# Two-layer adaptive-norm trunk with convolution, WKV recurrence and gated linear attention

A Trainium2 kernel in Tile, and a series of changes to it. Each change is traced through the code, then its result is given.

The kernel normalises and modulates 640 tokens of width 1024, split into high and low float32r parts, and multiplies them by streamed weight blocks on TensorE. Layer one runs eight `period` calls, each interleaving the sequential WKV chain of one head pair with dense products and, in all but the last, with convolution tiles and preparation for later pairs; layer two runs the gated linear attention. Most dense sums use the three PSUM banks of `psD`, small products and transposes use `psM` and `psC`, and ScalarE and VectorE evacuate them. Matmuls and transposes keep their program order on TensorE, while other ready work may be reordered by priority. Each tag has a fixed number of slots, and a tile's first write waits until an earlier tile's last access has freed a slot.

## The inputs

The reference program's inputs, by name, type and shape:

~~~text
x_prompt: float32 [1, 128, 1024]
x_sample: float32 [1, 512, 1024]
state_wkv: float32 [1, 1, 2, 16, 64, 64]
state_gla: float32 [1, 1, 2, 4, 128, 256]
c: float32 [1, 1024]
c_ctx: float32 [1024]
norm_g: float32 [2, 1024]
ada_w: float32 [2, 1024, 3072]
ada_b: float32 [2, 3072]
final_g: float32 [1024]
e_w_in: float32 [1, 1024, 8192]
e_w_out: float32 [1, 2048, 1024]
conv_w: float32 [1, 3, 1024]
wkv_w0: float32 [1, 2, 1024]
wkv_w1: float32 [1, 2, 1024, 64]
wkv_w2: float32 [1, 2, 64, 1024]
wkv_a0: float32 [1, 2, 1024]
wkv_a1: float32 [1, 2, 1024, 64]
wkv_a2: float32 [1, 2, 64, 1024]
wkv_k_k: float32 [1, 1024]
wkv_k_a: float32 [1, 1024]
wkv_r_k: float32 [1, 16, 64]
wkv_ln_w: float32 [1, 1024]
wkv_ln_b: float32 [1, 1024]
o_w_in: float32 [1, 1024, 3072]
o_w_out: float32 [1, 1024, 1024]
gla_gk1: float32 [1, 2, 1024, 16]
gla_gk2: float32 [1, 2, 16, 512]
gla_gk_b: float32 [1, 2, 512]
gla_g_norm: float32 [1, 256]
~~~

## The kernel

This version passes the check below. Parts that the changes do not touch are left out, as marked.

~~~python
import math
from contextlib import ExitStack
import concourse.bass as bass
import concourse.tile as tile
from concourse import mybir
from concourse._compat import with_exitstack
PR = {'NC0': 8,
 'CN': [[2, 1, 1], [1, 1, 1], [1, 1, 1], [1, 1, 1], [1, 1, 1], [1, 1, 1], [2, 2, 2]],
 'Q': 32,
 'plr': [0, 4],
 'pkk': [0, 2],
 'pkb': [3, 4],
 'pex': [4, 5, 6, 7, 8, 9, 10, 11],
 'ex0': [3, 4, 8, 9, 11, 13, 14, 15],
 'inv0': 16,
 'ib0': [44, 47],
 'lr0': [39, 47],
 'kk0': [38, 40],
 'pinv': 12,
 'pvr': 10,
 'pbo': [13, 14],
 'pkk1': [29, 31],
 'lr1': [0, 3],
 'ib': [44, 47],
 'pib': [30, 31],
 'plo': 5,
 'phi': 10,
 'psh': 1.0,
 'pinit': 30,
 'ex': [0, 1, 5, 7, 9, 11, 12, 13],
 'inv': 14,
 'vr': 26,
 'bo': [28, 30],
 'lr': [39, 47],
# ... lines 35 to 87 left out
 'ft7': [7, 14]}
F32 = mybir.dt.float32
F32R = mybir.dt.float32r
AF = mybir.ActivationFunctionType
ALU = mybir.AluOpType
AX = mybir.AxisListType
PSUM = bass.MemoryType.PSUM
P = 128
D = 1024
KT = 8
TOK = 640
WR = 3
HT = 320
NCH = 10
C = 64
B = 32
CW = math.exp(-0.5)
PCOLS = {}
# ... lines 106 to 111 left out
NPC = _off
CCOLS = {}
# ... lines 114 to 117 left out
NCC = _off
@with_exitstack
def tile_trunk(ctx, tc, A, O):
    nc = tc.nc
    V, S, G, T = nc.vector, nc.scalar, nc.gpsimd, nc.tensor
    CH, EV, SPL, PRE, FIN, BG = 0, 1000, 2000, 3000, 4000, 5000
    def mm(*a, **kw):
        tc.keep_in_program_order(T.matmul(*a, **kw))
    def tr(*a, **kw):
        tc.keep_in_program_order(T.transpose(*a, **kw))
    def E(i):
        return dict(V=V, G=G)[PR["en"][i]]
    ids = iter(range(10 ** 6))
    def prio(x):
        tc.cur_priority = int(x)
    cst = ctx.enter_context(tc.tile_pool(name="cst", bufs=1))
    wp = ctx.enter_context(tc.tile_pool(name="wp", bufs=1))
    hpool = ctx.enter_context(tc.tile_pool(name="hpool", bufs=1))
    psM = ctx.enter_context(tc.tile_pool(name="psM", bufs=2, space=PSUM))
    psD = ctx.enter_context(tc.tile_pool(name="psD", bufs=3, space=PSUM))
    e0 = ctx.enter_context(ExitStack())
    psC = e0.enter_context(tc.tile_pool(name="psC", bufs=1, space=PSUM))
    drp = ctx.enter_context(tc.tile_pool(name="drp", bufs=1, space=bass.MemoryType.DRAM))
    oT = drp.tile([2 * D, TOK], F32, name="oT")
    x1d = drp.tile([P, KT, TOK], F32, name="x1d")
    def pd(name):
        return psD.tile([P, 512], F32, tag="d", name=name)
    turn = [None]
    def pm(name):
        if turn[0] is not None:
            turn[0] += 1
            if turn[0] % 3 == 2:
                return psC.tile([P, 512], F32, tag="pbk", name=name)
        return psM.tile([P, 512], F32, tag="m", name=name)
    def evict(f):
        p = tc.cur_priority
        prio(min(EV, p))
        f()
        prio(p)
    prm = cst.tile([P, NPC], F32, name="prm")
    nc.sync.dma_start(prm, A["params"])
    con = cst.tile([P, NCC], F32, name="con")
    def cc(n, w, o=0):
        return con[:, CCOLS[n] + o:CCOLS[n] + o + w]
    def pc(n, i, w=1):
        return prm[:, PCOLS[n] + i:PCOLS[n] + i + w]
    ident = cc("id", 128)
    cf = cst.tile([P, 16], F32, name="cf")
    cth = cst.tile([P, 16], F32, name="cth")
# ... lines 167 to 169 left out
    mhalf = cst.tile([P, 20], F32, name="mhalf")
    G.memset(mhalf, -0.5)
    mcw = cst.tile([P, 1], F32, name="mcw")
    G.memset(mcw, -0.5 * CW)
    one = cst.tile([P, 1], F32, name="one")
    G.memset(one, 1.0)
    def rsqrt(x, n):
        G.tensor_tensor(x, x, mhalf[:, 0:n], op=ALU.pow)
    der = cst.tile([P, 80], F32, name="der")
    V.tensor_scalar(der[:, 0:32], pc("w0", 0, 32), 0.5, None, op0=ALU.mult)
    V.tensor_scalar(der[:, 32:40], pc("ka", 0, 8), 0.5, None, op0=ALU.mult)
    V.tensor_scalar(der[:, 40:48], pc("ka", 0, 8), -0.5, 1.0, op0=ALU.mult, op1=ALU.add)
    V.tensor_scalar(der[:, 48:72], pc("rk", 0, 24), 0.5, None, op0=ALU.mult)
    V.tensor_scalar(der[:, 72:80], pc("gn", 0, 8), 0.5, None, op0=ALU.mult)
    cwh = cst.tile([P, 24], F32, name="cwh")
    V.tensor_scalar(cwh, pc("convw", 0, 24), 0.5, None, op0=ALU.mult)
    mod = [cst.tile([P, 24, 2], F32, name=f"mod{l}") for l in range(2)]
    mul = [cst.tile([P, 8, 2], F32, name=f"mul{l}") for l in range(2)]
    def mod_bias(l, runs, ps, pin=lambda x: x):
        for (n, m, o) in runs:
            pin(V.tensor_tensor(mod[l][:, n:n + m], ps[:, 2 * o:2 * (o + m)].rearrange("p (a j) -> p a j", j=2),
                                pc("adab", l * 24 + n, m).unsqueeze(2).to_broadcast([P, m, 2]), op=ALU.add))
            if 8 <= n < 16:
                pin(V.scalar_tensor_tensor(mul[l][:, n - 8:n - 8 + m], mod[l][:, n:n + m], 1.0,
                                           pc("ng", l * 8 + n - 8, m).unsqueeze(2).to_broadcast([P, m, 2]), op0=ALU.add, op1=ALU.mult))
    def gemv_step(acc, w, kk, pin=lambda x: x):
        for j in range(2):
            c = cf[:, 2 * kk + j:2 * kk + j + 1]
# ... lines 198 to 202 left out
    def drain():
        while tiny:
            tiny.pop(0)()
    def mod_cols(b, acc):
        ps = []
        def col(i, j):
            if not ps:
                ps.append(pm(f"pmod{b}"))
            mm(ps[0][:, 2 * i + j:2 * i + j + 1], acc[j][:, P * i:P * i + P], one, start=True, stop=True)
            if i == 3 and j == 1:
                mod_bias(b // 6, ((4 * (b % 6), 4, 0),), ps[0])
        tiny.extend(lambda i=i, j=j: col(i, j) for i in range(4) for j in range(2))
    def sq_sum(acc, sq, k, e=G):
        if k:
            return e.tensor_tensor(acc, acc, sq, op=ALU.add)
        return e.tensor_copy(acc, sq)
    def norm_acc(pss, t0, t1, *sqs):
        for i, sq in enumerate(sqs):
            for t in range(t0, t1):
                mm(pss[:, t:t + 1], sq[:, (t - t0) * P:(t - t0 + 1) * P], one, start=i == 0 and t == t0, stop=i == len(sqs) - 1 and t == t1 - 1)
    def norm_rows(pss, pool, tag, name, t0, t1, p0, p1, bufs=1, pin=lambda x: x):
        n = t1 - t0
        rs = cst.tile([P, 5], F32, tag="rs", bufs=1, name="rs" + name)[:, 0:n]
        V.tensor_scalar(rs, pss[:, t0:t1], 1.0 / D, 1e-6, op0=ALU.mult, op1=ALU.add)
        G.tensor_tensor(rs, rs, mhalf[:, 0:n], op=ALU.pow)
        rb = pool.tile([P, 5, P], F32, tag=tag, bufs=bufs, name="rb" + name)[:, 0:n]
        pin(V.tensor_copy(rb, rs.unsqueeze(2).to_broadcast([P, n, P])))
# ... lines 230 to 233 left out
    GRP = ((128, 640, 1), (0, 128, 0))
    def modulate(x, k, l, rows, tmp, hh, hl, pin=lambda x: x, groups=GRP, by=V, part=None):
        for (a, b, j) in groups if part != 1 else ():
            m, sh, u = mul[l][:, k, j:j + 1], mod[l][:, k, j:j + 1], a - 128 * j
            pin(V.scalar_tensor_tensor(tmp[:, a:b], x[:, a:b], m, rows[1 - j][:, u:u + b - a], op0=ALU.mult, op1=ALU.mult))
            if by is V:
                S.activation(hh[:, k, a:b], tmp[:, a:b], AF.Identity, bias=sh)
            elif by is S:
                S.activation(tmp[:, a:b], tmp[:, a:b], AF.Identity, bias=sh)
            else:
                V.tensor_scalar(tmp[:, a:b], tmp[:, a:b], sh, None, op0=ALU.add)
        if part == 0:
            return
        if by is not V:
            u = slice(min(g[0] for g in groups), max(g[1] for g in groups))
            S.activation(hh[:, k, u], tmp[:, u], AF.Copy)
            G.tensor_tensor(hl[:, k, u], tmp[:, u], hh[:, k, u].bitcast(F32), op=ALU.subtract)
            return
        for (a, b, j) in groups:
            sh = mod[l][:, k, j:j + 1]
            pin(V.scalar_tensor_tensor(hl[:, k, a:b], tmp[:, a:b], sh, hh[:, k, a:b].bitcast(F32), op0=ALU.add, op1=ALU.subtract))
    H = {}
    def new_h():
        H["n"] = H.get("n", -1) + 1
        H["hi"] = hpool.tile([P, KT, TOK], F32R, tag="hi", name=f"hi{H['n']}")
        H["lo"] = hpool.tile([P, KT, TOK], F32R, tag="lo", name=f"lo{H['n']}")
    def split(pool, w, thi, tlo, bufs, name, le=G):
        hi = pool.tile(list(w.shape), F32R, tag=thi, bufs=bufs, name="hi_" + name)
        lo = pool.tile(list(w.shape), F32R, tag=tlo, bufs=bufs, name="lo_" + name)
# ... lines 263 to 267 left out
    def h_of(kk, t):
        return H["hi"][:, kk, t], H["lo"][:, kk, t]
    spl = [SPL]
    ahead = {}
    def weights(src, name, q, m=P):
        w = wp.tile([P, 2, m], F32, tag="wraw", bufs=WR, name=f"wr_{name}_{q}")
        nc.sync.dma_start(w, src[:, 2 * q:2 * q + 2])
        return split(wp, w, "whi", "wlo", 6, f"{name}_{q}")
    def dense(src, name, evac, mov=h_of, m=P, after=None, qs=(0, 1, 2, 3)):
# ... lines 277 to 283 left out
        pss_ = {}
        if mov is h_of:
            hh, hl = H["hi"], H["lo"]
            mov = lambda kk, t: (hh[:, kk, t], hl[:, kk, t])
        for (s, kk) in order:
            if kk == ks[0]:
# ... lines 290 to 308 left out
    CUTS = (slice(0, 384), slice(384, TOK))
    def dense_ko(blocks, ws, places):
        pr = tc.cur_priority
        ps = {}
        for kk in range(KT):
            for alloc, share in places:
                o = 0
                for (i, s) in share:
                    t = CUTS[s]
                    n = t.stop - t.start
                    if kk == 0:
                        if not o:
                            bank = alloc()
                        ps[i, s] = bank[:, o:o + n]
# ... lines 323 to 334 left out
    def dense_halves(blocks, mov=h_of):
        pr = tc.cur_priority
        ws = {}
        for s, qs in enumerate(((0, 1, 2, 3), (1, 2, 3, 0))):
            t = slice(s * HT, (s + 1) * HT)
            ps = [alloc(f"pd_{name}_{s}", s)[0:m, 0:HT] for (src, name, evac, m, alloc) in blocks]
            for i, q in enumerate(qs):
                if s == 0 or i == 3:
                    prio(SPL)
                    for (src, name, evac, m, alloc) in blocks:
                        w = wp.tile([P, 2, m], F32, tag="wraw", bufs=WR, name=f"wr_{name}_{q}_{s}")
# ... lines 346 to 360 left out
    def run(*gs):
        for g in gs:
            for _ in g:
                pass
    def evac_act(dst, func=AF.Copy, **kw):
        return lambda ps, t: S.activation(dst[:, t], ps, func, **kw)
    def p_lr(hp):
        w2h, w2l = {}, {}
        def load(i):
            w2 = wp.tile([P, 2, P], F32, tag="w2", name=f"w2_{hp}_{i}")
            nc.sync.dma_start(w2, A["w2"][hp, :, i])
            w2h[i] = wp.tile([P, 2, P], F32R, tag="w2h", bufs=2, name=f"w2h_{hp}_{i}")
            S.activation(w2h[i], w2, AF.Copy)
            return w2
        def low(i, w2):
            w2l[i] = wp.tile([P, 2, P], F32R, tag="w2l", name=f"w2l_{hp}_{i}")
            G.tensor_tensor(w2l[i], w2, w2h[i].bitcast(F32), op=ALU.subtract)
        low(1, load(1))
        raw0 = load(0)
        yield 0
        lw, ta = [], []
        for (lst, i, boff, tg) in ((ta, 1, 16, "ta"), (lw, 0, 0, "lw")):
            if not i:
                low(0, raw0)
                lwt = el.tile([P, 2, TOK], F32, tag="lw", name=f"lw{hp}")
            for d in range(2):
                o = et(f"{tg}{d}", f"{tg}{hp}_{d}") if i else lwt[:, d]
                b = der[:, boff + d * 8 + hp:boff + d * 8 + hp + 1]
                for s in range(2):
                    ps = pm(f"plr{hp}_{d}_{tg}_{s}")
                    t = slice(s * HT, (s + 1) * HT)
                    mm(ps[:, 0:HT], w2h[i][:, d], hlr[i, d][:, t], start=True, stop=False)
                    mm(ps[:, 0:HT], w2l[i][:, d], hlr[i, d][:, t], start=False, stop=True)
                    evict(lambda: S.activation(o[:, t], ps[:, 0:HT], AF.Tanh, scale=0.5, bias=b))
                    yield 270
                lst.append(o)
        for d in range(2):
            S.activation(lw[d], lw[d], AF.Identity, scale=-0.5 * CW, bias=mcw)
            for t in (slice(0, HT), slice(HT, TOK)):
                m, x = cc("sm", HT, d), lw[d][:, t]
                if d == 1:
                    m, x = m[:, ::-1], x[:, ::-1]
                V.tensor_tensor_scan(x, m, x, 0.0, op0=ALU.mult, op1=ALU.add)
        st[hp].update(lw=lw, ta=ta)
    new_h()
    ex = ctx.enter_context(ExitStack())
    xp = ex.enter_context(tc.tile_pool(name="xp", bufs=1))
    xT = xp.tile([P, KT, TOK], F32, name="xT")
    pss = psC.tile([P, 512], F32, tag="pa", name="pss0")
    def psc(tag, name):
        return psC.tile([P, 512], F32, tag=tag, name=name)
    hlr, fw = {}, {}
    FIRST = (A["w1"], A["a1"], A["ew"][40])
# ... lines 414 to 416 left out
    sqa = xp.tile([P, TOK], F32, name="sqa0")
    pin = tc.keep_in_program_order
    pgv, pmc, gw, r2 = {}, {}, {}, {}
    cfz = xp.tile([P, KT, 32], F32, name="cfz")
    G.memset(cfz, 0.0)
    G.tensor_copy(cfz[:, :, 0:2], cf.rearrange("p (k j) -> p k j", j=2))
    sel = xp.tile([P, 2], F32, name="sel")
    def load(g):
        for q in range(4):
            gw[g, q] = w = xp.tile([P, 2, 512], F32, tag="gw", bufs=12, name=f"gw{g}_{q}")
            pin(nc.sync.dma_start(w, A["ada0"][g, :, 2 * q:2 * q + 2]))
    def load_first(g):
        prio(SPL)
        for i, src in enumerate(FIRST):
            w = xp.tile([P, 2, P], F32, tag="fw", bufs=6, name=f"fw{g}_{i}")
# ... lines 432 to 434 left out
    def unit(g, i):
# ... lines 436 to 440 left out
        if i:
            prio(0)
            r2[g] = xp.tile([P, 512], F32, tag="r2", bufs=2, name=f"rows2_{g}")
            S.activation(r2[g], pgv[g], AF.Copy)
    def cols(g):
        pmc[g] = psc("pbk", f"pmodc{g}")
        for c in range(4):
            mm(pmc[g][:, 2 * c:2 * c + 2], r2[g][:, P * c:P * c + P], sel, start=True, stop=True)
    def rest(g):
        prio(0)
        mod_bias(0, ((8 + 2 * g, 2, 0), (2 * g, 2, 2)), pmc[g], pin)
        hf = [xp.tile([P, TOK], F32, tag="hf", bufs=2, name=f"hf{2 * g + i}") for i in range(2)]
# ... lines 453 to 455 left out
    def load_x():
        for q in range(4):
            pin(nc.sync.dma_start(xT[:, 2 * q:2 * q + 2], A["xT"][:, 2 * q:2 * q + 2]))
        pin(nc.sync.dma_start(con, A["consts"]))
    def squares():
        prio(0)
        for k in range(KT):
            sq = xp.tile([P, TOK], F32, tag="sq", bufs=2, name=f"sq{k}")
# ... lines 464 to 466 left out
    zero = xp.tile([P, 512], F32, name="zero")
# ... lines 468 to 473 left out
    V.tensor_copy(sel, cc("g4", 2))
    norm_acc(pss, 0, 5, sqa)
    rows = pm("prw00"), pm("prw01")
    nr = norm_rows(pss, xp, "rb", "0", 0, 5, *rows, pin=pin)
    next(nr)
    load(0)
    load_first(0)
# ... lines 481 to 483 left out
    cols(0)
    def dense_(n):
        for _ in range(n):
            next(first)
    n0, n1, n2, n3 = PR["su"]
    for g in range(4):
        rest(g)
        if g == 3:
# ... lines 492 to 494 left out
            lr0 = p_lr(0)
            next(lr0)
            prio(1)
            dense_(10)
            break
        load(g + 1)
        load_first(g + 1)
        dense_(n0)
        unit(g + 1, 0)
        dense_(n1)
        unit(g + 1, 1)
        dense_(n2)
        cols(g + 1)
        dense_(n3)
    ex.close()
    HS = (slice(0, 64), slice(64, 128))
    el = e0.enter_context(tc.tile_pool(name="el", bufs=1))
    wk = e0.enter_context(tc.tile_pool(name="wk", bufs=1))
    def et(tag, name, bufs=1):
        return el.tile([P, TOK], F32, tag=tag, bufs=bufs, name=name)
    def evac_lr(i, func):
        for d in range(2):
            hlr[i, d] = wk.tile([P, TOK], F32R, tag=f"hlr{i}{d}", name=f"hlr{i}{d}")
        def ev(ps, t):
            x = et(("cy", "cv")[i], f"hlr{i}_{t.start}")
            S.activation(x[:, t], ps, func)
            for d in range(2):
                R, Q = slice(64 * d, 64 * d + 64), slice(64 - 64 * d, 128 - 64 * d)
# ... lines 523 to 525 left out
    st, raws = {}, {}
    turn[0] = 0
    st[0] = dict(k=et("k", "k0"), ok="k")
    hlr.update({i: evac_lr(i, f) for i, f in enumerate((AF.Tanh, AF.Copy))})
    hlr[2] = evac_act(st[0]["k"])
    run(first)
    Ad, Td = (drp.tile([2, 2, 2, NCH, B, B], F32, name=n) for n in ("Ad", "Td"))
    gst = wk.tile([P, 20], F32, name="gst")
    def lanes_of(s):
        r = [(0, 0, 2 + s), (1, 1, 9 - s)]
        if s < 2:
            r.append((2, 0, s))
        elif s >= 6:
            r.append((2, 1, 7 - s))
        return r
    def conv_tile(j):
        b = {}
        def u():
            y0 = b["y"] = et("cy", f"cy{j}")
            yield from dense(A["ew"][j], f"u{j}", evac_act(y0))
        def gc():
            y0, cv = b["y"], et("cv", f"cv{j}")
            b["c"] = cv
            yield from dense(A["ew"][16 + j], f"gc{j}", lambda ps, t: V.tensor_tensor(y0[:, t], ps, y0[:, t], op=ALU.mult))
            w = [cwh[:, t * 8 + j:t * 8 + j + 1] for t in range(3)]
            S.activation(cv, y0, AF.Identity, scale=w[1])
# ... lines 552 to 557 left out
        def gb():
            cv = b["c"]
            yield from dense(A["ew"][8 + j], f"gb{j}", lambda ps, t: V.tensor_tensor(cv[:, t], ps, cv[:, t], op=ALU.mult))
        def zc():
            y0, cv = b["y"], b["c"]
# ... lines 563 to 571 left out
        return [u, gc, gb, zc]
    def p_k(hp):
        k = et("k", f"k{hp}")
        st.setdefault(hp, {})["k"] = k
        yield from dense(A["ew"][40 + hp], f"k{hp}", evac_act(k))
        st[hp]["ok"] = st[hp].get("ok", "") + "k"
    def p_r(hp):
        r = et("r", f"r{hp}")
        st[hp]["r"] = r
        yield from dense(A["ew"][32 + hp], f"r{hp}", evac_act(r))
        st[hp]["ok"] = st[hp].get("ok", "") + "r"
    def p_v(hp):
        v = et("v", f"v{hp}", 2)
        st[hp]["v"] = v
        yield from dense(A["ew"][48 + hp], f"v{hp}", evac_act(v))
        st[hp]["ok"] = st[hp].get("ok", "") + "v"
    def p_kk(hp):
        k = st[hp]["k"]
        kk = et("kk", f"kk{hp}")
        st[hp]["kk"] = kk
        for t in (slice(0, HT), slice(HT, TOK)):
            evict(lambda: S.activation(kk[:, t], k[:, t], AF.Square, scale=pc("kk", hp)))
        pss = []
        def sums(t):
            if not pss:
                pss.append(pm(f"pss{hp}"))
            mm(pss[0][:, 2 * t:2 * t + 2], kk[:, t * P:(t + 1) * P], cc("hs", 2), start=True, stop=True)
        tiny.extend(lambda t=t: sums(t) for t in range(5))
        yield 10
        drain()
        pss = pss[0]
        rn = el.tile([P, 10], F32, tag="rn", name=f"rn{hp}")
        V.tensor_scalar(rn, pss[:, 0:10], 1e-24, None, op0=ALU.max)
        rsqrt(rn, 10)
        rnb = et("gn", f"rnb{hp}")
        tc.keep_in_program_order(V.tensor_copy(rnb.rearrange("p (a x) -> p a x", x=64), rn.unsqueeze(2).to_broadcast([P, 10, 64])))
        st[hp]["rnb"] = rnb
        st[hp]["ok"] += "n"
        yield 10
    def p_kb(hp):
        k, kk, rnb = (st[hp][i] for i in ("k", "kk", "rnb"))
        for (t0, t1) in ((0, 3), (3, 5)):
            prb = pm(f"prb{hp}_{t0}")
            for t in range(t0, t1):
                tr(prb[:, (t - t0) * P:(t - t0 + 1) * P], rnb[:, t * P:(t + 1) * P], ident)
            u = slice(t0 * P, t1 * P)
            evict(lambda: V.scalar_tensor_tensor(kk[:, u], k[:, u], pc("kk", hp), prb[:, 0:(t1 - t0) * P], op0=ALU.mult, op1=ALU.mult))
            yield 300
    def v3(t, c0, c1):
        return t[:, c0 * C:c1 * C].rearrange("p (c x) -> p c x", x=C)
    def expand(hp, d, c0):
# ... lines 623 to 629 left out
        Pq = el.tile([P, HT], F32, tag="Pq", bufs=1, name="Pq" + nm)
        iP = el.tile([P, HT], F32, tag="iP", bufs=1, name="iP" + nm)
# ... lines 632 to 664 left out
    def pairs(hp, d, c0, m):
        q = st[hp]
        bk, ar = q["bk"][:, d, c0:c0 + m], q["ar"][:, d, c0:c0 + m]
        ps = [pm(f"pG{hp}_{d}_{c0}_{h}") for h in range(2)]
        for i in range(m):
            for h in range(2):
# ... lines 671 to 678 left out
    def expand_all(hp):
        q = st[hp]
        q["PC"] = wk.tile([P, 8, 3], F32, tag="PC", bufs=2, name=f"PC{hp}")
        q["ar"] = wk.tile([P, 2, NCH, 2, C], F32, tag="ar", bufs=2, name=f"ar{hp}")
        q["bk"] = wk.tile([P, 2, NCH, 2, C], F32, tag="bk", bufs=2, name=f"bk{hp}")
        q["G"] = [wk.tile([P, 2, NCH, 2 * C], F32, tag=f"G{h}", bufs=2, name=f"G{hp}_{h}") for h in range(2)]
# ... lines 685 to 700 left out
    def vrows(hp):
        q = st[hp]
        v = q["v"]
        assert "v" in q["ok"]
        q["V"] = wk.tile([P, NCH, 64], F32, tag="V", bufs=2, name=f"V{hp}")
        for (t0, t1) in ((0, 3), (3, 5)):
            ps = pm(f"pV{hp}_{t0}")
            for t in range(t0, t1):
                tr(ps[:, P * (t - t0):P * (t - t0) + P], v[:, t * P:(t + 1) * P], ident)
            pv = ps.rearrange("p (t h x) -> p t h x", t=4, h=2)
            def ev():
                for h in range(2):
                    for r in range(2):
                        S.activation(q["V"][HS[h], 2 * t0 + r:2 * t1:2], pv[HS[r], 0:t1 - t0, h], AF.Copy)
            evict(ev)
        q["ok"] += "w"
        yield 850
    def bonus(hp):
        q = st[hp]
        ta, r, v = q["ta"], q["r"], q["v"]
        E(7).tensor_tensor(ta[0], ta[0], ta[1], op=ALU.add)
        E(8).tensor_tensor(r, ta[0], r, op=ALU.mult)
        rkb = el.tile([P, P], F32, tag="iP", name=f"rkb{hp}")
        V.tensor_scalar(rkb.rearrange("p (h x) -> p h x", h=2), cc("hs", 2).unsqueeze(2).to_broadcast([P, 2, 64]), der[:, 48 + hp:49 + hp], None, op0=ALU.mult)
        bz = v
        for s in range(2):
            t = slice(s * HT, (s + 1) * HT)
            pb = pm(f"pbn{hp}_{s}")
            mm(pb[:, 0:HT], rkb, r[:, t], start=True, stop=True)
            evict(lambda: V.tensor_tensor(bz[:, t], pb[:, 0:HT], v[:, t], op=ALU.mult))
            yield 540
        q["bz"] = bz
        q["ok"] += "b"
    def inv_a(hp):
        Gt = st[hp]["G"]
        At = el.tile([80, 2 * TOK], F32, tag="lw", name=f"Ai{hp}")
        Ai, At = At[:, 0:B * B].rearrange("p (a b) -> p a b", b=B), At[:, B * B:]
        nc.sync.dma_start(Ai, Ad.rearrange("d b h c j t -> (d b h c) j t"))
        for i in range(1, B - 1):
            n = B - 1 - i
            tt = At[:, 0:n * i].rearrange("p (a b) -> p a b", b=n)
            V.tensor_tensor(tt, Ai[:, 0:i, i:i + 1].to_broadcast([80, i, n]),
                            Ai[:, i:i + 1, i + 1:].to_broadcast([80, i, n]), op=ALU.mult)
            V.tensor_tensor(Ai[:, 0:i, i + 1:], Ai[:, 0:i, i + 1:], tt, op=ALU.add)
        af = Ai.rearrange("p a b -> p (a b)")
        V.memset(af[:, 0:B * B:B + 1], 1.0)
        nc.sync.dma_start(Td.rearrange("d b h c j t -> (d b h c) j t"), Ai)
        for b in range(2):
            for d in range(2):
                for h in range(2):
                    r = 64 * (1 - h) + B * b
                    nc.sync.dma_start(Gt[h][r:r + B, d, :, C + B * b:C + B * b + B], Td[d, b, h].rearrange("c j t -> j c t"))
        st[hp]["ok"] += "i"
        yield 0
    def inv_b(hp):
        Gt = st[hp]["G"]
        R1, R2 = [[slice(64 * (1 - h) + B * b, 64 * (1 - h) + B * b + B) for h in range(2)] for b in range(2)]
        oac = st[hp]["oac"] = wk.tile([P, NCH, 64], F32, tag="oac", bufs=2, name=f"oac{hp}")
        T = oac.rearrange("p a x -> p (a x)").rearrange("p (c x) -> p c x", x=B)
        for h in range(2):
            for d in range(2):
                V.transpose(T[R1[h], NCH * d:NCH * d + NCH], Gt[h][R1[h], d, :, C:C + B])
        for j in range(2):
            pss = [pm(f"pT{hp}_{2 * j + d}")[:, 0:NCH * B].rearrange("p (c x) -> p c x", x=B) for d in range(2)]
            for d in range(2):
                for c in range(NCH):
                    for h in range(2):
                        if j == 0:
                            mm(pss[d][R2[h], c], Gt[h][R1[h], d, c, C + B:], T[R1[h], NCH * d + c], start=True, stop=True)
                        else:
                            mm(pss[d][R1[h], c], T[R2[h], NCH * d + c], Gt[h][R2[h], d, c, C + B:], start=True, stop=True)
            def ev():
                for d in range(2):
                    for h in range(2):
                        if j == 0:
                            S.activation(T[R2[h], NCH * d:NCH * d + NCH], pss[d][R2[h]], AF.Copy)
                        else:
                            S.activation(Gt[h][R1[h], d, :, C + B:], pss[d][R1[h]], AF.Copy)
            evict(ev)
            yield 1000
    def chain_init(hp):
        X = el.tile([P, HT], F32, tag="Pq", name=f"X{hp}_i")[:, 0:192].rearrange("p (l x) -> p l x", l=3)
        nc.sync.dma_start(X[:, 0:2], A["swkv"][hp])
        G.memset(X[:, 2], 0.0)
        st[hp]["X"] = X
        yield 0
    def bk_start(hp, s, ta):
# ... lines 788 to 794 left out
        bt = wk.tile([P, 3, P], F32, tag="bkt", bufs=2, name=f"bkt{hp}_{s}")
# ... lines 796 to 809 left out
    def chain_step(hp, s, gap):
        q = st[hp]
        X, PC, ar, Gt, Vt = q["X"], q["PC"], q["ar"], q["G"], q["V"]
        HB = HS[::-1]
# ... lines 814 to 817 left out
        ta, tu = (psC.tile([P, 512], F32, tag=t, name=f"{t}{hp}_{s}") for t in ("pa", "pu"))
# ... lines 819 to 824 left out
        def each(f, lanes):
            for lane in lanes:
                for h in range(2):
                    f(*lane, h)
        def x_mm(l, d, c, h):
            if full(l):
                mm(pr[HB[h], l], ar[HS[h], d, c, 1], X[HS[h], l], start=l == 0, stop=False)
        def v_mm(l, d, c, h):
            mm(pr[HB[h], l], Gt[h][HS[h], d, c, C:], Vt[HS[h], c], start=False, stop=l == nl - 1)
        each(x_mm, lanes)
        each(v_mm, lanes)
        XP = wk.tile([P, 3, 64], F32, tag="XP", name=f"XP{hp}_{s}")
# ... lines 837 to 842 left out
        rh = wk.tile([P, 3, 64], F32, tag="rh", name=f"rh{hp}_{s}")
        S.activation(rh[:, 0:nl], pr[:, 0:nl], AF.Copy)
        VU = wk.tile([P, 2, 3, 64], F32, tag="VU", name=f"VU{hp}_{s}")
# ... lines 846 to 858 left out
        def t_mm(l, d, c, h):
            mm(pr[HB[h], l], Gt[h][HB[h], d, c, C:], rh[HB[h], l], start=l == 0, stop=l == nl - 1)
# ... lines 861 to 866 left out
        def s_mm(l, d, c, h):
            mm(po[HS[h], 0, l], bt[:, l, 64 * h:64 * h + 64], VU[:, h, l], start=False, stop=False, skip_group_check=True)
        def o_mm(l, d, c, h):
            mm(po[HS[h], 1, l], Gt[h][:, d, c, 0:C], VU[:, h, l], start=False, stop=l == nl - 1, skip_group_check=True)
# ... lines 871 to 876 left out
        Xn = wk.tile([P, 3, 64], F32, tag="X", bufs=2, name=f"X{hp}_{s}")
# ... lines 878 to 885 left out
    def p_z(hp, tag="sz", after=None):
        sz = et(tag, f"sz{hp}")
        def zev(ps, t):
            S.activation(sz[:, t], ps, AF.Tanh, scale=0.5)
            V.scalar_tensor_tensor(sz[:, t], sz[:, t], 1.0, ps, op0=ALU.add, op1=ALU.mult)
        st[hp]["sz"] = sz
        yield from dense(A["ew"][56 + hp], f"zw{hp}", zev, after=after, qs=QC if after else (0, 1, 2, 3))
# ... lines 893 to 944 left out
    NHP = 8
    NC0 = PR["NC0"]
    conv = [g for j in range(8) for g in conv_tile(j)]
    DC = KT * 6 * 134
    def conv_next(n=1):
        x = [(FIN, conv.pop(0)) for _ in range(min(n, len(conv)))]
        return [(p, g()) for p, g in x]
    def chain_of(*gs):
        for g in gs:
            yield from g
    class Work:
        def __init__(self, p, g, n, first, last, ns, need=None):
            self.p, self.g, self.n, self.first, self.last, self.ns, self.done = p, g, n, first, last, ns, 0
            self.need = need
# ... lines 959 to 963 left out
        def upto(self, gap):
# ... lines 965 to 969 left out
            while self.done < want or (self.done >= self.n and self.g is not None):
                prio(self.p)
                self.done += 1
                if next(self.g, None) is None:
                    self.done, self.g = self.n, None
                    break
    class Period:
        def __init__(self, dense_, misc, gaps, skip, unit, share={}, base=750, w=None, paired=True):
            self.paired = paired
            self.dense, self.misc, self.g, self.credit = list(dense_), misc, 0, 0
            other = [0 if g < skip else base + PR["al"] * sum((m.want(g) - m.want(g - 1)) * m.ns for m in misc) for g in range(gaps)]
            other = [o * share.get(g, 1) for g, o in enumerate(other)]
            if w:
                other = [o * w[g // 3] for g, o in enumerate(other)]
            self.quota = [len(dense_) * unit * o / sum(other) for o in other]
        def rest(self):
            for m in self.misc:
                m.upto(10 ** 6)
            prio(CH)
        def small(self):
            for m in self.misc:
                m.upto(self.g)
        def __call__(self):
            back = self.paired and self.g % 2
            if not back:
                self.small()
            g = self.g
# ... lines 997 to 999 left out
            while self.dense and self.credit > 0:
                prio(self.dense[0][0])
                x = next(self.dense[0][1], None)
                if x is None:
                    self.dense.pop(0)
                else:
# ... lines 1006 to 1010 left out
    NOC = PR["noc"]
    yT = []
    oc = {}
    def load_conv(ks, tags):
        for k, t in zip(ks, tags):
            if k > 1:
                raws[k] = et(t, f"oraw{k}")
            elif k == 0:
                x = el.tile([P, 2, TOK], F32, tag="lw", name="oraw01")
# ... lines 1020 to 1028 left out
    QC = (1, 2, 3, 0)
    NS = PR["ns"]
    NORD = [NS, *[n for n in range(KT) if n != NS]] if NS < KT else list(range(KT))
# ... lines 1032 to 1037 left out
    def out_conv(n):
        y = yT[n // 4][:, n % 4]
        yield from dense(A["eo"][n, :, 0:12], f"eoc{n}", evac_act(y), out_of, qs=QC + (4, 5) if n != NS else QC)
    def resid(n, done=False):
# ... lines 1042 to 1045 left out
        for (a, b, j) in GRP:
            S.activation(y[:, a:b], y[:, a:b], AF.Copy, scale=mod[0][:, 16 + n, j:j + 1])
        G.tensor_tensor(y, y, x, op=ALU.add)
        yield 0
    def load_wkv(i):
        hi = wk.tile([P, 4, TOK], F32R, tag="G0", bufs=2, name=f"owh{i}")
        lo = wk.tile([P, 4, TOK], F32R, tag="G1", bufs=2, name=f"owl{i}")
        for k in range(4):
# ... lines 1054 to 1059 left out
            if k == 2:
                ow.append((hi, lo))
                yield 0
        yield 0
    def gemv(b):
        if b % 2:
            a2 = el.tile([P, 2, TOK], F32, tag="lw", name=f"gacc{b}")
            acc = [a2[:, j, 0:512] for j in range(2)]
        else:
            acc = [el.tile([P, 512], F32, tag=t, name=f"gacc{b}_{t}") for t in ("ta0", "ta1")]
        stage = ("r", "kk") if b < 6 else ("r", "kk", "sz")
        for kk in range(KT):
            w = el.tile([P, 512], F32, tag=stage[kk % len(stage)], name=f"gw{b}_{kk}")
# ... lines 1073 to 1076 left out
    def gemv_cols(b):
        mod_cols(b, oc[b])
        yield 0
    def period(hp):
        n = hp + 1
        z = "6" if hp == 6 else ""
        dense_, misc = [], []
        if hp:
            y = "7" if hp == 7 else z
            misc += [Work(FIN, fin_b(hp - 1), 1, PR["fb" + y], PR["fb" + y], 0), Work(FIN, fin_t(hp - 1), 2, *PR["ft" + y], 430)]
        if n < NHP:
            if hp == 0:
                misc += [Work(PRE, p_kb(1), 2, 0, 1, 270)]
            if hp == 0 and PR["lr1"]:
                misc += [Work(PRE, p_lr(1), 9, *PR["lr1"], 270)]
            misc += [Work(PRE, expand_all(n), 8, PR["ex" + z] if hp else PR["ex0"], None, 540, (n, "r"))]
            iv, ci, vr = (PR[x + z] for x in ("inv", "init", "vr"))
            iv = iv if hp else PR["inv0"]
            misc += [Work(EV + 500, inv_a(n), 1, iv, iv, 0, (n, "g")), Work(PRE, inv_b(n), 2, *PR["ib" if 0 < hp < 6 else "ib0"], 1000, (n, "i")), Work(CH, chain_init(n), 1, ci, ci, 0), Work(PRE, vrows(n), 1, vr, vr, 850, (n, "v")), Work(PRE, bonus(n), 2, *PR["bo" + z], 540, (n, "w"))]
            a, b, c = PR["CN"][hp]
            dense_ += [(PRE, p_v(n)), *conv_next(a)]
            if n + 1 < NHP:
                dense_ += [(PRE, p_k(n + 1)), *conv_next(b), (PRE, p_r(n + 1))]
                misc += [Work(PRE, p_lr(n + 1), 9, *PR["lr" if hp else "lr0"], 270, (n, "b")), Work(PRE, p_kk(n + 1), 2, *PR["kk" if hp else "kk0"], 10, (n + 1, "k")), Work(PRE, p_kb(n + 1), 2, *PR["kb"], 270, (n + 1, "n"))]
            else:
                dense_ += conv_next(b)
            dense_ += [(FIN, p_z(hp)), *conv_next(c)]
            if n + 1 == NHP:
                l0, l1 = PR["ld"]
                misc += [Work(BG, load_conv((2, 6, 0, 1), ("kk", "cy", "lw", "lw")), 1, l0, l0, 0)]
                misc += [Work(BG, load_conv((3, 4, 5), ("r", "ta0", "ta1")), 1, l1, l1, 0, (n, "b"))]
        else:
            yT.extend(wk.tile([P, 4, TOK], F32, tag=t, bufs=2, name="y" + t) for t in ("ar", "bk"))
            dense_ += [(FIN, p_z(7, "k", split_conv))]
            misc += [Work(FIN, fin_s(7, 0), 1, 41, 41, 0)]
            misc += [Work(EV, load_wkv(0), 2, PR["lw7"], PR["lw7"], 0)]
            dense_ += [(FIN, out_conv(i)) for i in NORD[:NOC]]
            misc += [Work(BG, chain_of(gemv(4), gemv(5)), 2, *PR["g45"], 0)]
            misc += [Work(BG, chain_of(*[x for i in range(4, 8) for x in (gemv_cols(i), gemv(i + 2))]), 8, *PR["g49"], 0)]
            misc += [Work(BG, chain_of(*[resid(i) for i in NORD[:NOC - 1]]), NOC - 1, *PR["res"], 0)]
        if n < NHP:
            return Period(dense_, misc, 48, 0, DC + 20, base=PR["base" + z])
        return Period(dense_, misc, 48, PR["skip7"], PR["unit7"] * DC + 20)
    prio(PRE)
    w1 = [] if PR["lr1"] else [Work(PRE, p_lr(1), 9, *PR["plr1"], 270, (0, "b"))]
    r0 = p_r(0)
    for _ in range(PR['rp']):
        next(r0)
    f = Period([(PRE, r0), (PRE, p_v(0)), *conv_next(NC0), (PRE, p_k(1)), *conv_next(), (PRE, p_r(1))], [
        Work(PRE, lr0, 8, *PR["plr"], 270), Work(PRE, p_kk(0), 2, *PR["pkk"], 10), Work(PRE, p_kb(0), 2, *PR["pkb"], 270),
        Work(PRE, expand_all(0), 8, PR["pex"], None, 540, (0, "r")),
        Work(EV + 500, inv_a(0), 1, PR["pinv"], PR["pinv"], 0, (0, "g")), Work(PRE, vrows(0), 1, PR["pvr"], PR["pvr"], 850, (0, "v")), Work(PRE, bonus(0), 2, *PR["pbo"], 540, (0, "w")),
        Work(PRE, inv_b(0), 2, *PR["pib"], 1000, (0, "i")), Work(CH, chain_init(0), 1, PR["pinit"], PR["pinit"], 0), *w1, Work(PRE, p_kk(1), 2, *PR["pkk1"], 10, (1, "k"))],
        PR["Q"], 0, DC + 20, dict.fromkeys(range(PR["plo"], PR["phi"]), PR["psh"]), paired=False)
    for _ in range(PR["Q"]):
        f()
    f.rest()
    for hp in range(NHP):
# ... lines 1135 to 1138 left out
        f.rest()
        prio(PRE + 100)
        run(fin_s(hp, 1 if hp == 7 else None))
    load1 = load_wkv(1)
    next(load1)
    run(*[out_conv(n) for n in NORD[NOC:KT - 1]])
    prio(CH)
# ... lines 1146 to 1150 left out
    ow4 = [wk.tile([P, 4, TOK], F32R, tag=t, bufs=2, name="ow4" + t).rearrange("p a b -> p (a b)") for t in ("ar", "bk")]
    ow4 = [x[:, 512 * i:512 * i + 512] for x in ow4 for i in range(5)]
    ow4 += [wk.tile([P, TOK], F32R, tag=f"hlr{i}{d}", name=f"ow4{i}{d}")[:, 0:512] for i in range(2) for d in range(2)]
    ow4 += [wk.tile([P, TOK], F32R, tag="oac", bufs=2, name=f"ow4oac{i}")[:, 0:512] for i in range(2)]
    ow4 = [x.rearrange("p (k m) -> p k m", m=P) for x in ow4]
    def load_eow(n):
        prio(SPL)
        for q in range(2 if n != NS else 4):
            hi, lo = ow4[2 * n:2 * n + 2] if q < 2 else ow4[16:18]
            k = 12 + 2 * q if q < 2 else 4 + 2 * q
            w = wp.tile([P, 2, P], F32, tag="wraw", bufs=WR, name=f"wr_eow{n}_{q}")
# ... lines 1162 to 1166 left out
    KORD = (0, 1, 2, 3, 4, 5, 6, 7), (2, 3, 4, 5, 6, 7, 0, 1)
    PARTS = (((0, 128, 0), (128, 384, 1)), ((384, 640, 1),))
    sqa = el.tile([P, TOK], F32, tag="kk", name="sqa1")
    sqs = {}
    def out_wkv(n, i):
# ... lines 1172 to 1184 left out
        for (c, d, j) in PARTS[i]:
            V.scalar_tensor_tensor(y[:, c:d], ps[:, c - a:d - a], mod[0][:, 16 + n, j:j + 1], y[:, c:d], op0=ALU.mult, op1=ALU.add)
        sq = sqs[n, i] = et(("sz", "r")[n % 2], f"sqx{n}_{i}")[:, 0:b - a]
        S.activation(sq, y[:, a:b], AF.Square)
# ... lines 1189 to 1196 left out
    for q, tag in enumerate(("w2h", "w2h", "w2l", "w2")):
        g = wp.tile([P, 2, P], F32R, tag=tag, bufs=2 if q < 2 else 1, name=f"gk2_{q}").rearrange("p a x -> p (a x)")
        x = wp.tile([P, 2, P], F32, tag="wraw", bufs=WR, name=f"gk2w{q}").rearrange("p a x -> p (a x)")
# ... lines 1200 to 1205 left out
    pss = psC.tile([P, 512], F32, tag="pa", name="pss1")
    turn[0] = None
    rows = pm("prw10"), pm("prw11")
    def norm1(i):
        t0, t1 = ((0, 3), (3, 5))[i]
        norm_acc(pss, t0, t1, sqa[:, t0 * P:t1 * P], sqs[7, i])
        yield
        yield from norm_rows(pss, el, "gn", f"1{i}", t0, t1, *(rowsb if i else rows))
    for n in range(KT):
        out_wkv(n, 0)
# ... lines 1216 to 1219 left out
    for n in range(KT):
        out_wkv(n, 1)
        if n == PR["na"][0]:
            next(na)
            prio(EV)
            next(na)
            prio(FIN)
        if n == PR["na"][1]:
# ... lines 1228 to 1247 left out
    lp = ctx.enter_context(tc.tile_pool(name="lp", bufs=1))
    psL = ctx.enter_context(tc.tile_pool(name="psL", bufs=1, space=PSUM))
    def lt(tag, name, bufs=1, w=TOK, dt=F32):
        return lp.tile([P, w], dt, tag=tag, bufs=bufs, name=name)
    con1 = lp.tile([P, 898], F32, name="con1")
    nc.sync.dma_start(con1, A["consts1"])
    vt = lp.tile([P, 5, D], F32, tag="vt", name="vt")
    hg = lp.tile([96, TOK], F32R, name="hg")
# ... lines 1256 to 1280 left out
    def p_q(i, h):
        t_ = lt(f"qk{i}", f"qk{i}{h}", 2)
        qk[i, h] = t_
        yield from dense(A["ow"][4 * i + h], f"qk{i}{h}", evac_act(t_, scale=128.0 ** -0.5 if i == 0 else 1.0))
    vT = {}
    def p_v1(n):
        v = vT[n] = lt("vT", f"vT{n}", 2)
        yield from dense(A["ow"][8 + n], f"vg{n}", (lambda ps, t: V.tensor_copy(v[:, t], ps)) if n in (1,) else evac_act(v))
# ... lines 1289 to 1306 left out
        def zev(ps, t):
            S.activation(z[:, t], ps, AF.Tanh, scale=0.5)
            V.scalar_tensor_tensor(z[:, t], z[:, t], 1.0, ps, op0=ALU.add, op1=ALU.mult)
        yield from dense(A["ow"][16 + n], f"zg{n}", zev)
        done.add(n)
    ISC = 1.0 / 16.0
    def gla(h):
        em, eb, qe, ke, Sm = {}, {}, {}, {}, {}
        hs = slice(256 * h, 256 * h + 256)
        for d in range(2):
# ... lines 1317 to 1319 left out
            mb = lp.tile([P, 3, 5], F32, tag=f"mb{d}", bufs=2, name=f"mb{h}_{d}")
# ... lines 1321 to 1335 left out
        for i, cs in enumerate(((0, 0), (1, 4), (2, 3), (3, 2), (4, 1))):
# ... lines 1337 to 1349 left out
            pS = psL.tile([P, 512], F32, tag="pS", name=f"pS{h}_{i}")
# ... lines 1351 to 1365 left out
        og = ogs[h] = lp.tile([P, 5, 256], F32, tag="og", bufs=2, name=f"og{h}")
        sso = lp.tile([P, 5], F32, tag="sso", bufs=2, name=f"sso{h}")
        def att(c):
            u = slice(c * P, c * P + P)
            pA = pm(f"patt{h}_{c}")
            at = lp.tile([P, 2, P], F32, tag="at", bufs=3, name=f"at{h}_{c}")
# ... lines 1372 to 1381 left out
        for i, c in enumerate(cs):
# ... lines 1383 to 1386 left out
            po = psL.tile([P, 512], F32, tag="po", bufs=2, name=f"po{h}_{c}")[:, 0:256]
# ... lines 1388 to 1425 left out
    def gate1_cols(b):
        mod_cols(b, g1[b])
        yield 0
# ... lines 1429 to 1447 left out
    def hgev(ps, t):
        S.activation(hg[:, t], ps, AF.Copy)
        V.tensor_tensor(hg[32:64, t], ps[32:64], hg[32:64, t].bitcast(F32), op=ALU.subtract)
# ... lines 1451 to 1454 left out
    late.update(gk1=hgev, qk10=ev10, po=lambda n: psL.tile([P, 512], F32, tag="po", bufs=2, name=n))
# ... lines 1456 to 1459 left out
    FILL = ([p_v1(2), p_vt(1), p_v1(3), p_vt(2), p_q(1, 1), p_vt(3), p_q(0, 1), p_zg(0)], [gate1(10), p_zg(1), p_v1(4), p_q(1, 2), p_vt(4), p_v1(5), p_q(0, 2), p_vt(5)],
# ... lines 1461 to 1464 left out
    x2 = hpool.tile([P, KT, TOK], F32, tag="hi", name="x2")
    pss = psL.tile([P, 512], F32, tag="pS", name="pss2")
    sqa = lt("qe0", "sqa2")
    sqs = {}
    wl = hpool.tile([P, KT, TOK], F32R, tag="lo", name="oow").rearrange("p a b -> p (a b)")
    vw = None
    pieces, oow = [], {}
    def room(n):
# ... lines 1473 to 1486 left out
        elif n == 6:
            vw = lp.tile([P, 5, D], F32R, tag="vt", name="oovt").rearrange("p a b -> p (a b)")
            pieces.extend(cut(vw, 16))
    def load_oo(n):
# ... lines 1491 to 1493 left out
        for q in range(4):
            w = wp.tile([P, 2, P], F32, tag="wraw", bufs=WR, name=f"wr_oo{n}_{q}")
# ... lines 1496 to 1570 left out
def pack(inputs):
# ... lines 1572 to 1574 left out
    A = {}
# ... lines 1576 to 1579 left out
    parts = [cc, col(g["norm_g"]), col(g["ada_b"]), col(g["conv_w"][0]), col(g["wkv_w0"][0]), col(g["wkv_a0"][0]),
             col(g["wkv_k_k"][0]), col(g["wkv_k_a"][0]), col(g["wkv_r_k"][0]), col(g["wkv_ln_w"][0]),
             col(g["wkv_ln_b"][0]), col(g["gla_gk_b"][0]), col(np.tile(g["gla_g_norm"][0], 4)), col(g["final_g"])]
# ... lines 1583 to 1585 left out
    def put(n, a):
        con[:, CCOLS[n]:CCOLS[n] + a.shape[1]] = a
# ... lines 1588 to 1609 left out
    def blocks(w, n):
        k = w.shape[0] // P
        return np.ascontiguousarray(w.reshape(k, P, w.shape[1] // n, n).transpose(2, 1, 0, 3))
# ... lines 1613 to 1635 left out
_OUTS = (("yT", (P, KT, TOK)), ("nswkv", (8, P, 2, 64)), ("nsgla", (2, 4, P, 256)))
# ... lines 1637 to 1641 left out
def kernel(**inputs):
# ... lines 1643 to 1647 left out
    for name, a in pack(inputs).items():
        arrays[f"in_{name}_dram"] = a
        A[name] = nc.dram_tensor(f"in_{name}_dram", a.shape, mybir.dt.from_np(a.dtype), kind="ExternalInput").ap()
    for i, (name, shape) in enumerate(_OUTS):
        O[name] = nc.dram_tensor(f"out_{i}_dram", shape, F32, kind="ExternalOutput").ap()
# ... lines 1653 to 1657 left out
~~~

## The check

Each version is built for the chip and then run in the instruction-level simulator with its race detector on. The run must end, and the outputs must be finite and agree with the reference within bounds. A version can fail by a data race (a PSUM bank conflict among them), a semaphore race, a deadlock, NaN or inf, wrong values, a read of memory that it has not written, or a refusal by the build. The simulator fills memory that was never written with NaN and refuses most reads of bytes that still belong to an earlier tile. Tile gives a tile its slot at its first write; tiles of one tag take their slots in the order in which the code first writes them, while other ready work may be reordered; a deadlock over slots is found when the kernel is built.

## Change 1, to the kernel above

~~~diff
--- before.py
+++ after.py
@@ -173,8 +173,15 @@
     G.memset(mcw, -0.5 * CW)
     one = cst.tile([P, 1], F32, name="one")
     G.memset(one, 1.0)
+    I32 = mybir.dt.int32
     def rsqrt(x, n):
-        G.tensor_tensor(x, x, mhalf[:, 0:n], op=ALU.pow)
+        y, t = (cst.tile([P, 20], F32, tag=g, name=f"{g}{next(ids)}")[:, 0:n] for g in ("rsy", "rst"))
+        V.tensor_scalar(y.bitcast(I32), x.bitcast(I32), 1, None, op0=ALU.arith_shift_right)
+        V.tensor_scalar(y.bitcast(I32), y.bitcast(I32), -1, 0x5f3759df, op0=ALU.mult, op1=ALU.add)
+        for i in range(3):
+            V.tensor_tensor(t, y, y, op=ALU.mult)
+            V.scalar_tensor_tensor(t, t, -0.5, x, op0=ALU.mult, op1=ALU.mult)
+            V.scalar_tensor_tensor(y if i < 2 else x, t, 1.5, y, op0=ALU.add, op1=ALU.mult)
     der = cst.tile([P, 80], F32, name="der")
     V.tensor_scalar(der[:, 0:32], pc("w0", 0, 32), 0.5, None, op0=ALU.mult)
     V.tensor_scalar(der[:, 32:40], pc("ka", 0, 8), 0.5, None, op0=ALU.mult)
~~~

The change replaces the GpSimd `pow` in `rsqrt` with a VectorE bit-shift seed and three Newton steps in two shared scratch tiles. Two things are to be checked: whether the integer multiply-add on `y.bitcast(I32)` gives a seed close enough for three steps to reach the bounds, and whether each call's reads of `rsy` and `rst` finish before the next call writes those slots.

The two seed lines run on VectorE over `bitcast(I32)` views. The Trainium skill ("VectorE: DVE Perf Modes") says VectorE computes in fp32, with integers exact only below 2^24. For positive x the shifted pattern lies below 2^30, where fp32 spacing is at most 64. `0x5f3759df` and the sum lie below 2^31, with spacing at most 128. The roundings add at most 32 + 64 + 64 = 160 pattern units, about 2e-5 relative, against the seed formula's own 3.4e-2.

Each Newton step turns an error e into 1.5e²: 1.8e-3, then 4.8e-6, then less than fp32 rounding. `p_kk`, the only caller printed, floors its sums at 1e-24, a positive normal number, so the seed is close enough.

`cst` has `bufs=1`, so `rsy` and `rst` own one slot each. A call issues 2 + 9 VectorE instructions that need only x and one another. The last reads t and y and writes x. None waits for a later call, so both slots are released and the next call's first writes follow. Every scratch column read was written earlier in that call.

Verdict: it passes the check.

Result: the version passed the check.

## Change 2, to the kernel above

~~~diff
--- before.py
+++ after.py
@@ -134,7 +134,7 @@
     wp = ctx.enter_context(tc.tile_pool(name="wp", bufs=1))
     hpool = ctx.enter_context(tc.tile_pool(name="hpool", bufs=1))
     psM = ctx.enter_context(tc.tile_pool(name="psM", bufs=2, space=PSUM))
-    psD = ctx.enter_context(tc.tile_pool(name="psD", bufs=3, space=PSUM))
+    psD = ctx.enter_context(tc.tile_pool(name="psD", bufs=1, space=PSUM))
     e0 = ctx.enter_context(ExitStack())
     psC = e0.enter_context(tc.tile_pool(name="psC", bufs=1, space=PSUM))
     drp = ctx.enter_context(tc.tile_pool(name="drp", bufs=1, space=bass.MemoryType.DRAM))
~~~

The change cuts the `psD` pool from three buffers to one, so that all tiles from `pd` share one PSUM bank. Two things are to be checked: whether `dense` finishes and evacuates one `pd` tile before it first writes the next, and whether the multi-block users, `dense_halves` and `dense_ko`, never need more than one `d` tile open at once.

The first caller of `dense` to run, `r0 = p_r(0)`, comes after `run(first)`. The product over `FIRST` therefore meets the single slot before any `dense` does.

`FIRST` names three blocks of `TOK` = 640 fp32 columns. That is 1920 columns against 512 per bank, so at least four banks. `rest(g)` supplies two of eight contraction tiles, so no sum ends before `rest(3)`. Both `m` slots hold `rows`, and `pbk` serves `cols(g)`. `psC` has only `pa` and `pu` left, so at least two banks come from `pd`.

In `dense_ko`, `for kk in range(KT):` is the outer loop and `bank = alloc()` runs for every place at kk 0. The first `pd` tile takes the only `d` slot; the second one's first matmul waits for it. `mm` keeps program order, so the first tile's matmuls for kk 1 to 7 stand behind that wait. Its evacuation needs kk 7, and its release needs the evacuation. Two tiles must be open with one slot, and the circle is closed: a deadlock.

Verdict: it deadlocks.

Result: the version deadlocked.

~~~text
DeadlockException: Deadlock detected!
Tile first1_270 (needed by I-271, InstMatmult from kernel.py::125) is waiting for a slot of tag 'd' of pool 'psD' (bufs=1); all of that tag's slots are held by first0_266.
Tile wr_r0_3_543 (needed by I-544, InstDMACopy from kernel.py::274) is waiting for a slot of tag 'wraw' of pool 'wp' (bufs=3); all of that tag's slots are held by wr_r0_0_525, wr_r0_1_531, wr_r0_2_537.
Tile w2_1_1_2072 (needed by I-2073, InstDMACopy from kernel.py::371) is waiting for a slot of tag 'w2' of pool 'wp' (bufs=1); all of that tag's slots are held by w2_0_0_555.
Tile w2l_0_0_758 (needed by I-759, InstTensorTensor from kernel.py::377) is waiting for a slot of tag 'w2l' of pool 'wp' (bufs=1); all of that tag's slots are held by w2l_0_1_553.
[cut]
~~~

## Change 3, to the kernel above

~~~diff
--- before.py
+++ after.py
@@ -133,8 +133,8 @@
     cst = ctx.enter_context(tc.tile_pool(name="cst", bufs=1))
     wp = ctx.enter_context(tc.tile_pool(name="wp", bufs=1))
     hpool = ctx.enter_context(tc.tile_pool(name="hpool", bufs=1))
-    psM = ctx.enter_context(tc.tile_pool(name="psM", bufs=2, space=PSUM))
-    psD = ctx.enter_context(tc.tile_pool(name="psD", bufs=3, space=PSUM))
+    psM = ctx.enter_context(tc.tile_pool(name="psM", bufs=1, space=PSUM))
+    psD = ctx.enter_context(tc.tile_pool(name="psD", bufs=1, space=PSUM))
     e0 = ctx.enter_context(ExitStack())
     psC = e0.enter_context(tc.tile_pool(name="psC", bufs=1, space=PSUM))
     drp = ctx.enter_context(tc.tile_pool(name="drp", bufs=1, space=bass.MemoryType.DRAM))
~~~

The change reduces `psM` from two buffers to one and `psD` from three to one, leaving the allocation functions as they were. Two things are to be checked: whether callers that hold two `pm` tiles at once, such as `rows` and `pairs`, can get both, and whether `dense`, `dense_halves` and `dense_ko` need no more than one open `d` tile.

`rows = pm("prw00"), pm("prw01")` runs while `turn[0]` is None, so both tiles carry tag `m` of `psM`, now with one slot. `modulate` reads `rows[1 - j]` for both groups of `GRP`: 512 columns of `prw00` and 128 of `prw01`, for every k. `rest(g)` covers k = 2g and 2g + 1, so both stay live until k = 7.

Token block 0 belongs to `prw01`; if that tile is written first, it holds the slot, and the write of `prw00` waits on TensorE. `mm` and `tr` keep program order, so `cols(3)`, traced after `rest(0)`, stays behind that write. `rest(3)` needs `pmc[3]` from `cols(3)`. The last read of `prw01` never comes, so its slot is never freed: two live tiles, one slot. The opposite order of writing closes the same circle. `pairs`, which also takes two tiles, comes later.

`psD` holds a second fault: `dense_ko` keeps every place's bank open from kk 0 to 7, and three `FIRST` blocks of 640 columns need at least four 512-column banks, of which `pa` and `pu` can supply two. Those matmuls read what `modulate` makes from `rows`, so the `m` deadlock is met first.

Verdict: it deadlocks.

Result: the version deadlocked.

~~~text
DeadlockException: Deadlock detected!
Tile prw00_164 (needed by I-209, InstMatmult from kernel.py::127) is waiting for a slot of tag 'm' of pool 'psM' (bufs=1); all of that tag's slots are held by prw01_165.
Tile wr_r0_3_543 (needed by I-544, InstDMACopy from kernel.py::274) is waiting for a slot of tag 'wraw' of pool 'wp' (bufs=3); all of that tag's slots are held by wr_r0_0_525, wr_r0_1_531, wr_r0_2_537.
Tile w2_1_1_2072 (needed by I-2073, InstDMACopy from kernel.py::371) is waiting for a slot of tag 'w2' of pool 'wp' (bufs=1); all of that tag's slots are held by w2_0_0_555.
Tile w2l_0_0_758 (needed by I-759, InstTensorTensor from kernel.py::377) is waiting for a slot of tag 'w2l' of pool 'wp' (bufs=1); all of that tag's slots are held by w2l_0_1_553.
[cut]
~~~
